# A change to a kernel

A Trainium2 kernel in Tile. Each change is traced through the code before it is run; then its result is given, and at the end why.

## The inputs

From the reference program:

~~~python
D_MODEL = 1024
BATCH = 1
SEQ = 512
DEPTH = 2
CTX_LEN = 256
GRID_W = 64
HEAD_DIM = 64
MIX_DIM = D_MODEL
NORM_EPS = 1e-6
RWKV_HEADS = D_MODEL // 4 // HEAD_DIM
RWKV_DIM = RWKV_HEADS * HEAD_DIM
RWKV_W_LORA = 64
RWKV_A_LORA = 64
RWKV_G_LORA = 128
RWKV_COLS = 3 * RWKV_DIM + 2 * RWKV_W_LORA + 2 * RWKV_A_LORA + RWKV_G_LORA
RWKV_GN_EPS = 64e-5
MLA_HEADS = D_MODEL // 2 // HEAD_DIM
MLA_NOPE = 64
MLA_ROPE = 32
MLA_V = HEAD_DIM
MLA_QK = MLA_NOPE + MLA_ROPE
MLA_Q_RANK = D_MODEL // 2
MLA_KV_RANK = D_MODEL // 4
MLA_DIM = MLA_HEADS * MLA_V
MLA_COLS = MLA_Q_RANK + MLA_KV_RANK + MLA_ROPE
Q_BLOCK = 128
ROPE_BASE = 10000.0
MLSTM_HEADS = D_MODEL // 4 // HEAD_DIM
MLSTM_QK = HEAD_DIM // 2
MLSTM_V = HEAD_DIM
MLSTM_DIM = MLSTM_HEADS * MLSTM_V
MLSTM_CHUNK = 64
GATE_SOFTCAP = 15.0
MLSTM_COLS = 2 * MLSTM_HEADS * MLSTM_QK + 2 * MLSTM_DIM + 4 * MLSTM_HEADS
IN_COLS = RWKV_COLS + MLA_COLS + MLSTM_COLS
FFN_HIDDEN = -(-8 * D_MODEL // (3 * 256)) * 256
~~~

The reference program's inputs, by name, type and shape:

~~~text
x: float32 [1, 512, 1024]
c: float32 [1, 1024]
ctx: float32 [1, 256, 1024]
c_ctx: float32 [1024]
mod_w: float32 [2, 1024, 6144]
mod_b: float32 [2, 6144]
norm1_g: float32 [2, 1024]
norm2_g: float32 [2, 1024]
w_in: float32 [2, 1024, 2736]
w_out: float32 [2, 1024, 1024]
ffn_w_in: float32 [2, 1024, 5632]
ffn_w_out: float32 [2, 2816, 1024]
rwkv_mu: float32 [2, 1152]
rwkv_w0: float32 [2, 2, 256]
rwkv_w2: float32 [2, 2, 64, 256]
rwkv_a0: float32 [2, 2, 256]
rwkv_a2: float32 [2, 2, 64, 256]
rwkv_g2: float32 [2, 128, 256]
rwkv_k_k: float32 [2, 256]
rwkv_k_a: float32 [2, 256]
rwkv_r_k: float32 [2, 4, 64]
rwkv_ln_g: float32 [2, 256]
rwkv_ln_b: float32 [2, 256]
mla_q_norm_g: float32 [2, 512]
mla_w_uq: float32 [2, 512, 768]
mla_kv_norm_g: float32 [2, 256]
mla_w_ukv: float32 [2, 256, 1024]
mla_q_qknorm_g: float32 [2, 96]
mla_k_qknorm_g: float32 [2, 96]
mlstm_conv_w: float32 [2, 3, 256]
mlstm_conv_b: float32 [2, 256]
mlstm_i_b: float32 [2, 2, 4]
mlstm_f_b: float32 [2, 2, 4]
mlstm_norm_g: float32 [2, 256]
~~~

## The kernel

This version passes the check below. Parts that the changes do not touch are left out, as marked.

~~~python
import math
from contextlib import ExitStack
from itertools import chain
import numpy as np
import concourse.bass as bass
import concourse.tile as tile
from concourse import mybir
from concourse._compat import with_exitstack
F32 = mybir.dt.float32
F32R = mybir.dt.float32r
I32 = mybir.dt.int32
AF = mybir.ActivationFunctionType
ALU = mybir.AluOpType
AX = mybir.AxisListType
PSUM = bass.MemoryType.PSUM
LZ = 3
GATES = 13
PACE = ((-1, 0), (-6, 2.8))
DRAM = bass.MemoryType.DRAM
P = 128
D = 1024
KD = D // P
TL, TC = 512, 256
T = TL + TC
NT = T // P
DEPTH = 2
FH = 2816
KF = FH // P
PARTS = (8, 7, 7)
EPS = 1e-6
GN_EPS = 64e-5
CDEC = 0.5 * math.exp(-0.5)
QK_SCALE = 96.0 ** -0.5
MAGIC = float(0x5F3759DF)
N_IN = 22
COLS = {}
# ... lines 37 to 42 left out
N_COL = _n
MOD_PE = [m for k in range(5) for m in (k, KD + k)]
MOD_DVE = [(0, m) for m in range(48) if m not in MOD_PE] + [(1, m) for m in range(48)]
FIRST = (0, 1, 2, 5, 3, 6, 4, 7)
def constants():
# ... lines 48 to 50 left out
    ident = np.eye(P, dtype=f)
# ... lines 52 to 63 left out
    c["c_maskn"] = np.tile(-0.5 * (s > t), (2, 1)).astype(f)
    lev = [(s // l == t // l) & (s % l < l // 2) & (t % l >= l // 2) for l in (32, 64)]
    c["c_lev"] = np.tile(np.stack(lev, 1), (2, 1, 1)).astype(f)
# ... lines 67 to 69 left out
    c["c_r64"] = np.tile((np.arange(256) % 64 != 0).astype(f), (P, 1))
# ... lines 71 to 80 left out
def pack(inp):
    f = np.float32
    a = {k: np.asarray(v) for k, v in inp.items()}
    o = {}
    def cm(w, width=P):
        *b, K, M = w.shape
        w = w.reshape(*b, K // P, P, M // width, width)
        n = len(b)
        return np.ascontiguousarray(w.transpose(*range(n), n + 2, n + 1, n, n + 3))
    def km(w):
        *b, K, M = w.shape
        n = len(b)
        return np.ascontiguousarray(w.reshape(*b, K // P, P, M).transpose(*range(n), n + 1, n, n + 2))
    o["xT"] = km(np.concatenate([a["x"][0], a["ctx"][0]], 0).T)
    o["cT"] = km(np.stack([a["c"][0], a["c_ctx"]], 1))
    mw = a["mod_w"]
    o["mod_p"] = cm(mw[0])[MOD_PE]
    o["mod_d"] = np.stack([np.ascontiguousarray(mw[l, :, m * P:m * P + P].T) for l, m in MOD_DVE])
    o["cB"] = np.broadcast_to(np.stack([a["c"][0], a["c_ctx"]], 0), (P, 2, D)).copy()
    w = a["w_in"]
    z = lambda n: np.zeros(w.shape[:2] + (n,), f)
    m0 = 1152 + 800
    w = np.concatenate([w[..., :1152], w[..., 1152:1920], w[..., 1920:1952], w[..., m0 + 768:m0 + 784], z(80),
                        w[..., m0:m0 + 768]], -1)
    o["w_in"] = cm(w)
    def heads(v, axis):
        s = v.shape
        v = v.reshape(*s[:axis], 2, 2, 64, *s[axis + 1:])
        return np.swapaxes(v, axis, axis + 1).reshape(s)
# ... lines 110 to 120 left out
    col = lambda v: v.reshape(DEPTH, -1, P).transpose(0, 2, 1)
# ... lines 122 to 128 left out
    row = np.concatenate([a["mla_q_qknorm_g"][:, 64:], a["mla_k_qknorm_g"][:, 64:], gb], 1)
# ... lines 130 to 137 left out
def trunk(ctx, tc, I, out, dbg=None):
    nc = tc.nc
    pe, ve, ac, gp, sp = nc.tensor, nc.vector, nc.scalar, nc.gpsimd, nc.sync
    cst = ctx.enter_context(tc.tile_pool(name="cst", bufs=1))
    wp = ctx.enter_context(tc.tile_pool(name="wp", bufs=2))
    hp = ctx.enter_context(tc.tile_pool(name="hp", bufs=8))
    sm = ctx.enter_context(tc.tile_pool(name="sm", bufs=2))
    dr = ctx.enter_context(tc.tile_pool(name="dr", bufs=1, space=DRAM))
    def dump(name, ap):
        if dbg is not None and name in dbg:
            gp.dma_start(out=dbg[name], in_=ap)
    def const(name, pool=None):
        t = (pool or cst).tile(list(I[name].shape), F32, name=name, tag=name, bufs=1)
        sp.dma_start(out=t, in_=I[name])
        return t
    cT = const("cT")
    modb = const("mod_b")
# ... lines 155 to 157 left out
    ident, flip = idj[:, 0], idj[:, 1]
    ones1, hsel = sel[:, 0:1], sel[:, 1:3]
    one128 = cst.tile([P, P], F32, name="one128")
    gp.memset(one128, 1.0)
    def col(l, name, j=0, n=1):
        a = COLS[name][0] + j
        return cols[:, l, a:a + n]
    def rsqrt(dst, src, w, tag):
        t = sm.tile([P, 24], F32, name="nwt" + tag, bufs=1)[:, :w]
        ve.tensor_scalar(dst.bitcast(I32), src.bitcast(I32), 1, None, ALU.logical_shift_right)
        ve.tensor_scalar(dst.bitcast(I32), dst.bitcast(I32), -1.0, MAGIC, ALU.mult, ALU.add)
        for _ in range(3):
            ve.tensor_tensor(t, dst, dst, ALU.mult)
            ve.scalar_tensor_tensor(t, t, -0.5, src, ALU.mult, ALU.mult)
            i = ve.scalar_tensor_tensor(dst, t, 1.5, dst, ALU.add, ALU.mult)
        return i
    def split(hi, lo, src, en=ve):
        ac.activation(hi, src, AF.Copy)
        return en.tensor_tensor(lo, src, hi.bitcast(F32), ALU.subtract)
    def weight(src, k, m, en=ve):
        raw = wp.tile([P, 1024], F32, name="wr", bufs=2)[:, :k * m].rearrange("p (k m) -> p k m", m=m)
        hi = wp.tile([P, 1024], F32R, name="wh", bufs=2)[:, :k * m].rearrange("p (k m) -> p k m", m=m)
        lo = wp.tile([P, 1024], F32R, name="wl", bufs=2)[:, :k * m].rearrange("p (k m) -> p k m", m=m)
        sp.dma_start(out=raw, in_=src)
        split(hi, lo, raw, en)
        return hi, lo
    def pages(n, order=None):
        t = {k: hp.tile([P, 2, T], F32R, name="hpage") for k in order or range(n)}
        return [(t[k][:, 0], t[k][:, 1]) for k in range(n)]
    def mm3(o, a, b, start, stop):
        pe.matmul(o, a[0], b[0], start=start, stop=False)
        pe.matmul(o, a[0], b[1], start=False, stop=False)
        pe.matmul(o, a[1], b[0], start=False, stop=stop)
    KORD = (0, 1, 6, 7, 2, 3, 4, 5)
    def spans(nt):
        return ((0, TL), (TL, nt)) if nt > TL else ((0, nt),)
    def gemm(pool, parts, act, ranges, order=None):
        kl = [(h, lo, j, k0 + j) for h, lo, k0 in parts for j in order or range(h.shape[1])]
        for a, b in ranges:
            ps = pool.tile([P, 512], F32, name="gm")[:, :b - a]
            for i, (h, lo, j, k) in enumerate(kl):
                for n, (x, y) in enumerate(((h, 0), (h, 1), (lo, 0))):
                    pe.matmul(ps, x[:, j], act[k][y][:, a:b], start=(i == 0 and n == 0),
                              stop=(i == len(kl) - 1 and n == 2))
            yield ps, a, b
    sc = cst.tile([P, KD, 2], F32, name="sc")
    ac.activation(sc, cT, AF.Tanh, scale=0.5)
    ve.scalar_tensor_tensor(sc, sc, 1.0, cT, ALU.add, ALU.mult)
    ve.tensor_scalar(sc, sc, 0.5, None, ALU.mult)
    mods = [cst.tile([P, 48, 2], F32, name=f"mod{l}") for l in range(DEPTH)]
    gains = [cst.tile([P, 2, KD, 2], F32, name=f"gain{l}") for l in range(DEPTH)]
    def mod_pe(k, wk, bufs, pool):
        ps = pool.tile([P, 512], F32, name="mps")[:, :4].rearrange("p (m s) -> p m s", s=2)
        for i in range(2):
            w = wk.tile([P, KD, P], F32, name="wm", bufs=bufs)
            sp.dma_start(out=w, in_=I["mod_p"][2 * k + i])
            for j in range(KD):
                mm = pe.matmul(ps[:, i], w[:, j], sc[:, j], start=(j == 0), stop=(j == KD - 1))
        m = slice(k, k + KD + 1, KD)
        ve.tensor_tensor(mods[0][:, m], ps, modb[:, 0, m].unsqueeze(2).to_broadcast([P, 2, 2]), ALU.add)
        gain(0, 0, k, k + 1)
        return mm
    def silu_rows(wk):
        cb = wk.tile([P, 2, D], F32, name="cB", bufs=1)
        t = wk.tile([P, 2, D], F32, name="cT2", bufs=1)
        sp.dma_start(out=cb, in_=I["cB"])
        ac.activation(t, cb, AF.Tanh, scale=0.5)
        for s in range(2):
            ve.scalar_tensor_tensor(cb[:, s], t[:, s], 1.0, cb[:, s], ALU.add, ALU.mult)
        return cb, t
    def mod_dve(l, m, cb, t, wk, bufs):
        w = wk.tile([P, D], F32, name="wm", bufs=bufs)
        md = sp.dma_start(out=w, in_=I["mod_d"][MOD_DVE.index((l, m))])
        for s in ((1, 0) if l == 0 or m < 16 else (0,)):
            ve.tensor_tensor_reduce(out=t[:, s], in0=w, in1=cb[:, s], scale=0.5, scalar=modb[:, l, m:m + 1],
                                    op0=ALU.mult, op1=ALU.add, accum_out=mods[l][:, m, s:s + 1])
        return md
    def gain(l, which, a=0, b=KD):
        n = 1 if l == DEPTH - 1 and which == 1 else 2
        s = mods[l][:, 24 * which + 8 + a:24 * which + 8 + b, :n]
        g = col(l, ("g1", "g2")[which], a, b - a).unsqueeze(2).to_broadcast([P, b - a, n])
        ve.scalar_tensor_tensor(gains[l][:, which, a:b, :n], s, 1.0, g, ALU.add, ALU.mult)
    def norm_stat(acc, X, k, a, b, tmp, en):
        if k == 0:
            ac.activation(acc[:, a:b], X[:, k, a:b], AF.Square)
        else:
            sq = tmp.tile([P, 512], F32, name="sq")[:, :b - a]
            ac.activation(sq, X[:, k, a:b], AF.Square)
            en.tensor_tensor(acc[:, a:b], acc[:, a:b], sq, ALU.add)
    def norm_scale(acc, rng, pm):
        a0 = rng[0][0]
        w = (rng[-1][1] - a0) // P
        ss = pm.tile([P, 512], F32, name="ss", bufs=1)
        for n in range(w):
            pe.matmul(ss[:, n:n + 1], acc[:, a0 + n * P:a0 + n * P + P], ones1, start=True, stop=True)
        rs = sm.tile([P, 8], F32, name="rs")[:, :w]
        ms = sm.tile([P, 8], F32, name="ms")[:, :w]
        ve.tensor_scalar(ms, ss[:, :w], 1.0 / D, EPS, ALU.mult, ALU.add)
        i = rsqrt(rs, ms, w, "n")
        out = []
        for a, b in rng:
            bc = pm.tile([P, 512], F32, name="psm")[:, :b - a]
            for n in range((b - a) // P):
                r = rs[:, (a - a0) // P + n:(a - a0) // P + n + 1]
                pe.matmul(bc[:, n * P:(n + 1) * P], r.to_broadcast([P, P]), ident, start=True, stop=True)
            out.append((bc, a, b))
        return out, i
    def norm_page(l, which, X, h, bc, k, a, b, tmp):
        s = int(a >= TL)
        u = tmp.tile([P, 512], F32, name="hu", bufs=3)[:, :b - a]
        ve.tensor_tensor(u, X[:, k, a:b], bc, ALU.mult)
        ac.activation(u, u, AF.Identity, bias=mods[l][:, 24 * which + k, s:s + 1],
                      scale=gains[l][:, which, k, s:s + 1])
        split(h[k][0][:, a:b], h[k][1][:, a:b], u, (ve, gp)[k % 2])
    zs = [dr.tile([N_IN - 8, P, T], F32, name=f"zs{l}") for l in range(DEPTH)]
    ktd = dr.tile([8, 96, T], F32, name="ktd")
    qtd = dr.tile([8, 96, T], F32, name="qtd")
    xs = dr.tile([P, KD, TL], F32, name="xs")
    def in_weight(l, m):
        return [(*weight(I["w_in"][l, m], KD, P), 0)]
    def pads(z):
        for i in (0, 513, 770):
            gp.memset(z[:, i:i + 1], 0.0)
    def shift(t, z, u, c, n):
        e = 769 if n > TL else 512
        ve.tensor_tensor(u[:, :e], z[:, 0:e], z[:, 2:e + 2], ALU.add)
        for a, b in ((0, TL), (TL, n)):
            if b > a:
                o = a + (a > 0)
                i = ve.scalar_tensor_tensor(t[:, a:b], u[:, o:o + b - a], c, t[:, a:b], ALU.mult, ALU.add)
        return i
    ORDER = ((4, 5, 0, 1, 2, 3), (5, 4, 3, 2, 1, 0))
    WK = [(p, j, slice(64 * j, 64 * j + 64), slice(64 - 64 * j, 128 - 64 * j)) for p in range(2) for j in range(2)]
    def joint(a0, a1):
        return bass.AP(tensor=a0.tensor, offset=a0.offset,
                       ap=[list(a0.ap[0]), [a1.offset - a0.offset, 2]] + [list(x) for x in a0.ap[1:]])
    def rwkv_in(l, ctx_out, h, rp, rq, tp, pm, pc, each):
        nt = T if ctx_out else TL
        der = rp.tile([P, 24], F32, name="der")
        hrow = const("c_hrow", tp)
        mu = col(l, "mu", 0, 9)
        ve.tensor_scalar(der[:, 0:9], mu, -1.0, 1.0, ALU.mult, ALU.add)
# ... lines 300 to 302 left out
        vt, yt = (rp.tile([P, 2, T], F32, name=n) for n in ("vt", "yt"))
        rr, kx, kk = (rq.tile([P, 2, T], F32, name=n) for n in ("rr", "kx", "kk"))
        wa = [q.tile([P, T], F32, name="wa") for q in (rp, rq)]
        vx = tp.tile([P, 2, T], F32, name="vx", bufs=1)
        dst = [rr[:, 0], rr[:, 1], kx[:, 0], kx[:, 1], vx[:, 0], vx[:, 1], *wa]
        ks, kr = (rp.tile([P, 24], F32, name=n) for n in ("ks", "kr"))
        vt = vt[:, :, :].rearrange("p a (n b) -> p (a n) b", b=256)
        def keys():
            ssk = pm.tile([P, 512], F32, name="psm")[:, :24].rearrange("p (n h) -> p n h", h=4)
            for p in range(2):
                sq = tp.tile([P, T], F32, name="zk")
                ac.activation(sq, kx[:, p], AF.Square, scale=col(l, "kk", p))
                for n in range(NT):
                    pe.matmul(ssk[:, n, 2 * p:2 * p + 2], sq[:, n * P:(n + 1) * P], hsel, start=True, stop=True)
            ve.tensor_scalar(ks, ssk.rearrange("p n h -> p (n h)"), 1e-24, None, ALU.max)
            rsqrt(kr, ks, 24, "r")
            krr = tp.tile([P, T], F32, name="zk")[:4]
            for a, b in ((0, 4), (4, 6)):
                pk = pm.tile([P, 512], F32, name="psm")
                for n in range(a, b):
                    pe.transpose(pk[:4, (n - a) * P:(n - a + 1) * P], kr[:, n * 4:n * 4 + 4], ident)
                ac.activation(krr[:, a * P:b * P], pk[:4, :(b - a) * P], AF.Copy)
            for p in range(2):
                for a, b in ((0, 512), (512, T)):
                    bc = pm.tile([P, 512], F32, name="psm")[:, :b - a]
                    pe.matmul(bc, hrow[:, p], krr[:, a:b], start=True, stop=True)
                    ve.scalar_tensor_tensor(kk[:, p, a:b], kx[:, p, a:b], col(l, "kk", p), bc, ALU.mult, ALU.mult)
        def values():
            for n in range(NT):
                ps = pm.tile([P, 512], F32, name="psm")
                for p in range(2):
                    pe.transpose(ps[:, p * P:(p + 1) * P], vx[:, p, n * P:(n + 1) * P], ident)
                ac.activation(vt[:, n], ps[:, :256], AF.Copy)
        for m in (2, 3, 4, 5, 6, 7, 0, 1):
            n = nt if m in (0, 1) else T
            z = tp.tile([P, 772], F32, name="zp")
            pads(z)
            t = dst[m]
            for ps, a, b in gemm(pc, in_weight(l, m), h, spans(n), None if l else FIRST):
                o = 1 if a == 0 else 2
                ac.activation(z[:, a + o:b + o], ps, AF.Copy)
                ac.activation(t[:, a:b], ps, AF.Copy, scale=der[:, m:m + 1])
            u = tp.tile([P, 772], F32, name="zu")
            i = shift(t, z, u, der[:, 9 + m:10 + m], n)
            if m == 6:
                ac.activation(t[:, :n], t[:, :n], AF.Tanh)
            each(i)
            if m == 3:
                keys()
# ... lines 352 to 354 left out
        bs = rp.tile([P, NT, 4], F32, name="bs")
        psb = pm.tile([P, 512], F32, name="psm")[:, :24].rearrange("p (n h) -> p n h", h=4)
        for p in range(2):
            rk = tp.tile([P, T], F32, name="zk")
# ... lines 359 to 364 left out
    def rwkv_scan(l, ctx_out, data, wk, rs, pm, pc):
        rr, kx, kk, vt, yt, wa, bs, der = data
        hw = wk.tile([P, 8], F32, name="hw", bufs=1)
        ve.tensor_scalar(hw, cols[:, l, COLS["w0"][0]:COLS["a0"][1]], 0.5, None, ALU.mult)
        lora = wk.tile([P, 2, 256], F32, name="lora", bufs=1)
# ... lines 370 to 372 left out
        S = rs.tile([P, 2, 2, 64], F32, name="st")
        gp.memset(S, 0.0)
        flat = lambda ap: ap.rearrange("p a b -> p (a b)")
        el = lambda: wk.tile([P, 2, 2, P], F32, name="el", bufs=4)
        q64 = lambda n, **k: wk.tile([P, 2, 2, 2, 64], F32, name=n, **k)
        f8 = lambda t: t[:, :, :, :, :].rearrange("p d a c b -> p (d a c) b")
        flat8 = lambda t: t[:, :, :, :, :].rearrange("p d a c b -> p (d a c b)")
        ps512 = lambda: pm.tile([P, 512], F32, name="psm")
        v8 = lambda t: t.rearrange("p (q b) -> p q b", b=64)
        b8 = lambda m: m.unsqueeze(1).to_broadcast([P, 8, 64])
        def prep(nd, has_y):
            tok = [slice(n * P, (n + 1) * P) for n in nd]
            both = lambda t: joint(t[:, :, tok[0]], t[:, :, tok[1]])
            def lowrank(i):
                t = el()
                ps = [ps512()[:, :256].rearrange("p (a t) -> p a t", a=2) for d in range(2)]
                for p in range(2):
                    for d in range(2):
                        hr = slice(64 * d, 64 * d + 64)
                        pe.matmul(ps[d][:, p], lora[hr, i, p * P:(p + 1) * P], wa[i][hr, tok[d]], start=True, stop=True)
                for d in range(2):
                    for p in range(2):
                        c = 4 * i + 2 * d + p
                        ac.activation(t[:, d, p], ps[d][:, p], AF.Tanh, scale=0.5, bias=hw[:, c:c + 1])
                return t
# ... lines 398 to 404 left out
            ex = wk.tile([P, 2, 2, 2, 65], F32, name="ex", bufs=1)
# ... lines 406 to 411 left out
            wl = rs.tile([P, 2, 2, 2], F32, name="wl", bufs=2)
# ... lines 413 to 423 left out
            pr = rs.tile([P, 2, 2, 2, 2, 64], F32, name="pr")
            kb = wk.tile([P, 2, 2, 2, 2, 64], F32, name="kb", bufs=1)
# ... lines 426 to 445 left out
            U = q64("ntr", bufs=1)
            ve.tensor_tensor(f8(U), pnv, b8(maskn), ALU.mult)
            nq = 2 if has_y else 1
            av = wk.tile([P, 2, 2, 2, 2, 64], F32, name="av", bufs=1)
            ar = rs.tile([P, 2, 2, 2, 2, 64], F32, name="ar")
# ... lines 451 to 464 left out
            kt = rs.tile([P, 2, 2, 2, 2, 64], F32, name="kt")
# ... lines 466 to 473 left out
            vu = rs.tile([P, 2, 2, 2, 2, 64], F32, name="vu")
# ... lines 475 to 478 left out
            x1 = rs.tile([P, 2, 2, 2, 64], F32, name="x1", bufs=1)
# ... lines 480 to 486 left out
            tb = lambda: wk.tile([P, 16, 2, 16], F32, name="tb", bufs=1)
# ... lines 488 to 491 left out
            N = wk.tile([P, 16, 16], F32, name="nb", bufs=1)
            X = wk.tile([P, 16, 16], F32, name="xb", bufs=1)
# ... lines 494 to 499 left out
            tm = wk.tile([P, 512], F32, name="iz", bufs=1)
# ... lines 501 to 506 left out
            W = wk.tile([P, 8, 8], F32, name="wb", bufs=1)
# ... lines 508 to 513 left out
            MT, M = q64("imt"), q64("im")
# ... lines 515 to 519 left out
            def each(x, y):
                o = pm.tile([P, 512], F32, name="inv")
                for q, (d, p, c) in enumerate(dpc):
                    a, b = (x, y) if not isinstance(x, tuple) else (x[d], y[d])
                    for j in range(2):
                        hr = slice(64 * j, 64 * j + 64)
                        i = pe.matmul(v8(o)[hr, q], a[hr, d, p, c], b[hr, d, p, c], start=True, stop=True)
                marks.append(i)
                return o
            pz = each(U, M)
            Z = q64("iz", bufs=1)
            ve.tensor_tensor(f8(Z), v8(pz), b8(lev[:, 0]), ALU.mult)
            p1, p2 = each(MT, Z), each(Z, MT)
            M2, MT2 = q64("im"), q64("imt")
            ve.tensor_tensor(flat8(M2), p1, flat8(M), ALU.add)
            ve.tensor_tensor(flat8(MT2), p2, flat8(MT), ALU.add)
            pz = each(U, M2)
            Z = q64("iz", bufs=1)
            ve.tensor_tensor(f8(Z), v8(pz), b8(lev[:, 1]), ALU.mult)
            p1 = each((MT2, Z), (Z, MT2))
            mf = rs.tile([P, 2, 2, 2, 64], F32, name="mf", bufs=1)
            for d, m in ((0, M2), (1, MT2)):
# ... lines 542 to 544 left out
        def scan(nd, has_y, pr, ar, kt, vu, x1, mf, wl):
# ... lines 546 to 549 left out
            for e in range(2):
                cd = (e, 1 - e)
                pA = pc.tile([P, 2, 2, 2, 64], F32, name="pA")
                pB = pc.tile([P, 2, 2, 2, 64], F32, name="pB")
                for d, p, j, hr in dpj:
                    pe.matmul(pA[hr, 0, d, p], pr[hr, d, p, cd[d], 0], S[hr, d, p], start=True, stop=True)
                xsb = rs.tile([P, 2, 2, 64], F32, name="xsb", bufs=1)
# ... lines 557 to 565 left out
                S2 = rs.tile([P, 2, 2, 64], F32, name="st")
# ... lines 567 to 580 left out
                S = S2
# ... lines 582 to 586 left out
    def rwkv_post(l, ctx_out, data, y, wk, pm):
        rr, kx, kk, vt, yt, wa, bs, der = data
        nn = (T if ctx_out else TL) // P
        g2 = wk.tile([P, 256], F32, name="g2", bufs=1)
        sp.dma_start(out=g2, in_=I["g2"][l])
        n_ = nn * P
        z = wk.tile([P, 772], F32, name="gz", bufs=1)
        pads(z)
        sp.dma_start(out=z[:, 1:513], in_=zs[l][0, :, 0:512])
# ... lines 596 to 601 left out
        u = wk.tile([P, 772], F32, name="gu", bufs=1)
# ... lines 603 to 606 left out
        half = lambda: wk.tile([P, 256], F32, name="ph", bufs=3)
        st = wk.tile([P, 3, NT, 4], F32, name="pst", bufs=1)
# ... lines 609 to 620 left out
        for n in range(nn):
# ... lines 622 to 628 left out
            py = pm.tile([P, 512], F32, name="bc")
            pgt = pm.tile([P, 512], F32, name="bc")
# ... lines 631 to 643 left out
    LAT_ONLY = (8, 9, 10, 11, 12, 16, 20, 21)
    def in_rest(l, ctx_out, h, krt, wk, pool, marks):
        for at, m in enumerate((15, 13, 14, 9, 10, 11, 12, 16, 17, 18, 19, 20, 21, 8)):
            if at == GATES:
                yield
            i = int(PACE[l][0] + PACE[l][1] * at)
            with behind(marks[i:i + 1] if i >= 0 else ()):
                in_tile(l, ctx_out, h, krt, wk, pool, m)
    def in_tile(l, ctx_out, h, krt, wk, pool, m):
        if True:
            n = TL if (not ctx_out and m in LAT_ONLY) else T
            for ps, a, b in gemm(pool, in_weight(l, m), h, spans(n)):
                z = wk.tile([P, 512], F32, name="ze", bufs=2)[:, :b - a]
# ... lines 657 to 660 left out
                pt = pool.tile([P, 512], F32, name="gm")[:, :(b - a) // P * 48].rearrange("p (n c) -> p n c", c=48)
# ... lines 662 to 664 left out
    def page(wk, l, m, n, tag, **kw):
        t = wk.tile([P, 772], F32, name=tag, **kw)[:, :n]
        sp.dma_start(out=t, in_=zs[l][m - 8, :, :n])
        return t
    def latent(l, tiles, gname, n, wk, pool):
        ss = pool.tile([P, 512], F32, name="gm")[:, :8]
        nn, K = n // P, len(tiles)
        parts = pages(K)
        acc = None
# ... lines 674 to 686 left out
        ms = sm.tile([P, 8], F32, name="ms")[:, :nn]
        rs = sm.tile([P, 8], F32, name="r" + gname, bufs=1)[:, :nn]
# ... lines 689 to 691 left out
    def mla_up(l, ctx_out, lat, wk, pm, krt):
        nq = T if ctx_out else TL
        (ckv, rkv), (cq, rq) = lat
        rope = const("c_rope", wk)
        rows = wk.tile([P, 64], F32, name="rows", bufs=1)
        sp.dma_start(out=rows, in_=I["rows"][:, l, 0:64])
        def up(act, wt, n, M):
            ps = pm.tile([P, 512], F32, name="up")[:, :M]
            for k in range(len(act)):
                mm3(ps, [x[:, n * P:(n + 1) * P] for x in act[k]], wt[k], k == 0, k == len(act) - 1)
            return ps
        def up_weight(name, K, a, b):
            wt = []
            for k in range(0, K, 2):
                hi, lo = weight(I[name][l, :, k:k + 2, a:b], 2, b - a)
                wt += [(hi[:, i], lo[:, i]) for i in range(2)]
            return wt
        rt = wk.tile([P, 2, 4, 64], F32, name="rt", bufs=1)
# ... lines 710 to 715 left out
        def rotate(t, i, n0, n1, H):
            m = min(n1, 4) - n0
            if m > 0:
                v, f = t[:, :m], rt[:, i, n0:n0 + m]
                b = wk.tile([P, 4, 4, 32], F32, name="rb", bufs=1)[:, :m, :H]
# ... lines 721 to 730 left out
        def by_channel(src, H, dst, n, h0):
            for a in range(0, H, 4):
                ps = pm.tile([P, 512], F32, name="bc")
                for h in range(4):
                    pe.transpose(ps[:96, h * P:(h + 1) * P], src[:, a + h], ident)
                t = wk.tile([96, 4, P], F32, name="stg", bufs=3)
                ac.activation(t, ps[:96, :512].rearrange("p (h b) -> p h b", b=P), AF.Copy)
                sp.dma_start(out=dst[h0 + a:h0 + a + 4, :, n * P:(n + 1) * P].rearrange("h c t -> c h t"), in_=t)
        def heads(act, r, wt, n0, n1, H, w, extra, dst, h0):
            t = wk.tile([P, 3, 8, 96], F32, name="kn")
            t = t[:, :, :, :].rearrange("p n h c -> p (n h) c")[:, :(n1 - n0) * H]
            t = t.rearrange("p (n h) c -> p n h c", h=H)
            st = wk.tile([P, 2, 24], F32, name="qst")[:, :, :(n1 - n0) * H]
            for n in range(n0, n1):
# ... lines 745 to 747 left out
                sq = wk.tile([P, 512], F32, name="ksq")[:, :H * w].rearrange("p (h b) -> p h b", b=w)
# ... lines 749 to 765 left out
        kr2 = wk.tile([P, NT, 1, 32], F32, name="kr2", bufs=1)
        ks = wk.tile([P, NT], F32, name="ks1", bufs=1)
        sq = wk.tile([P, 512], F32, name="ksq")[:, :NT * 32].rearrange("p (n c) -> p n c", c=32)
# ... lines 769 to 779 left out
        V = [hp.tile([P, NT, 256], F32, name="hpage") for _ in range(4)]
# ... lines 781 to 793 left out
    def mla_attend(l, ctx_out, y, V, wk, pm, pv):
        nq = T if ctx_out else TL
        psum = lambda: pm.tile([P, 512], F32, name="mx")
        qkg = const("qkg", wk)
        idr = wk.tile([P, P], F32R, name="idr", bufs=1)
        ac.activation(idr, ident, AF.Copy)
        def load(h):
            r = []
            for src, i, n in ((ktd, 1, T), (qtd, 0, nq)):
                t = wk.tile([96, T], F32, name="kq", bufs=2)[:, :n]
                sp.dma_start(out=t, in_=src[h, :, :n])
                hi, lo = (wk.tile([97, T], F32R, name=f"k{i}{j}")[:, :n] for j in range(2))
# ... lines 806 to 812 left out
        def maxima(kq, q0, q1, k0):
            kh, kl, qh, ql = kq
            w = q1 - q0
            mr = wk.tile([P, 4], F32R, name="mr")
            for n in range(q0, q1):
                ps = pm.tile([P, 1024], F32, name="mx", bufs=1)
# ... lines 819 to 824 left out
            pt = pm.tile([P, 512], F32, name="pt")
# ... lines 826 to 829 left out
        def attend(h, kq, q0, q1, k0):
            kh, kl, qh, ql = kq
            w, qs = (q1 - q0) * P, slice(q0 * P, q1 * P)
            po = pv.tile([P, 512], F32, name="po")
            kts = range(k0 // P, NT)
            for kt in kts:
                ks = slice(kt * P, (kt + 1) * P)
                ps = pv.tile([P, 512], F32, name="st")[:, :w]
# ... lines 838 to 840 left out
                e = wk.tile([P, 512], F32, name="pe", bufs=4)
# ... lines 842 to 847 left out
            row = wk.tile([P, 512], F32, name="row")[o:o + 1, :w]
            ac.activation(row, po[o:o + 1, :w], AF.Copy)
            pd = pm.tile([P, 512], F32, name="pt")
            for n in range(q1 - q0):
                pe.transpose(pd[:, n:n + 1], row[:, n * P:(n + 1) * P], one128[o:o + 1, 0:1])
            r = wk.tile([P, 4], F32, name="rden")
            ve.reciprocal(r[:, :q1 - q0], pd[:, :q1 - q0])
            bc = pm.tile([P, 512], F32, name="pt")
# ... lines 856 to 862 left out
        for _ in maxima(kq, *ranges[0]):
# ... lines 864 to 877 left out
    def gates(l, krt, Q, wk, pool):
        psum = lambda: pool.tile([P, 512], F32, name="gm")
        room = [wk.tile([P, 772], F32, name="lz", bufs=LZ) for _ in range(2)]
        used = [0, 0]
        def small(i, *s):
            n = math.prod(s)
            t = room[i][:, used[i]:used[i] + n]
            used[i] += n
            if len(s) == 1:
                return t
            names = "abcd"[:len(s)]
            return t.rearrange(f"p ({' '.join(names)}) -> p {' '.join(names)}", **dict(zip(names, s)))
        gb = wk.tile([P, 16], F32, name="gb", bufs=1)
        sp.dma_start(out=gb, in_=I["rows"][:, l, 64:80])
        cap = small(0, NT, 16)
        ve.tensor_tensor(cap, krt[:, :, 32:48], gb.unsqueeze(1).to_broadcast([P, NT, 16]), ALU.add)
        ac.activation(cap, cap, AF.Tanh, scale=1.0 / 15)
        c5 = cap.rearrange("p n (d g h) -> p n g d h", d=2, g=2)
        G = small(0, NT, 2, 8)
# ... lines 897 to 901 left out
        ac.activation(l4, l4, AF.Ln, bias=1.0)
# ... lines 903 to 910 left out
        pt = psum()
        for g in range(2):
            pe.transpose(pt[:48, g * P:(g + 1) * P], st[:, g].rearrange("p n h -> p (n h)"), ident)
        R = NT * 8
# ... lines 915 to 920 left out
        pr = psum()
        for i, t in enumerate((b, ml)):
            pe.matmul(pr[0:1, R * i:R * i + R], t[:, P - 1:P], ident[0:R, 0:R], start=True, stop=True)
        row = sm.tile([1, 3 * R], F32, name="grow", bufs=1)
# ... lines 925 to 931 left out
        mi = sm.tile([P, 1], F32, name="gmi", bufs=1)[:R]
# ... lines 933 to 939 left out
        pt = psum()
# ... lines 941 to 950 left out
    def conv(l, nt, wk):
        qk = hp.tile([P, 2, T], F32, name="hpage")
        for j in range(2):
            n = nt if j == 0 else T
            z = wk.tile([P, 772], F32, name="lz", bufs=LZ)
# ... lines 956 to 971 left out
    def mlstm(l, ctx_out, y, qk, wk, pm, Q):
        nt = T if ctx_out else TL
        ng = wk.tile([P, 2], F32, name="ng", bufs=1)
# ... lines 975 to 983 left out
        kt = wk.tile([P, NT, P], F32, name="mkt", bufs=1)
        va = wk.tile([P, NT, 4, 65], F32, name="mva", bufs=1)
        gp.memset(va[:, :, :, 64:65], 1.0)
        vz = [page(wk, l, 18 + j, T, "mz") for j in range(2)]
        for n in range(NT):
            ps = pm.tile([P, 512], F32, name="psm")
# ... lines 990 to 994 left out
        hs = hp.tile([P, NT, 256], F32, name="hpage")
        seen = set()
        C = []
        for d in range(2):
            c = wk.tile([P, 4, 65], F32, name=f"C{d}", bufs=1)
            gp.memset(c, 0.0)
            C.append(c)
        def chunk(d, i, n):
# ... lines 1003 to 1005 left out
            pbn = pm.tile([P, 512], F32, name="psm")
            pb = pbn[:, :P]
            sb = wk.tile([P, 4, 32], F32, name="sb", bufs=1)
# ... lines 1009 to 1011 left out
            so = wk.tile([P, 1], F32, name="so")
            ve.tensor_copy(so, pb[:, end:end + 1])
            if has_y:
                qd = wk.tile([P, P], F32, name="qd")
                ve.tensor_tensor(qd, q[:, tok], pb, ALU.mult)
                pss = pm.tile([P, 512], F32, name="psm")
                pbg = pm.tile([P, 512], F32, name="psm")
                qz = wk.tile([P, 4, P], F32, name="m4", bufs=3)
# ... lines 1020 to 1025 left out
                s = wk.tile([P, 4, P], F32, name="m4", bufs=3)
                ve.tensor_tensor(s, pss.rearrange("p (h t) -> p h t", t=P),
                                 tri[:, d].unsqueeze(1).to_broadcast([P, 4, P]), ALU.mult)
                x = wk.tile([P, 4, P], F32, name="m4", bufs=3)
# ... lines 1030 to 1039 left out
                r = wk.tile([P, 4, 1], F32, name="mr")
# ... lines 1041 to 1045 left out
                if n in seen:
                    t = wk.tile([P, 4, 64], F32, name="m1")
# ... lines 1048 to 1054 left out
            kd = wk.tile([P, 4, 32], F32, name="kd4", bufs=1)
            gp.tensor_tensor(kd, kt[:, n].rearrange("p (h b) -> p h b", b=32),
                             Q[:, 3, i, c4].unsqueeze(2).to_broadcast([P, 4, 32]), ALU.mult)
            pc = pm.tile([P, 512], F32, name="psm")[:, :260].rearrange("p (h b) -> p h b", b=65)
            pe.matmul(pc.rearrange("p h b -> p (h b)"), kd[:, :, :].rearrange("p h b -> p (h b)"),
                      va[:, n].rearrange("p h b -> p (h b)"), start=True, stop=True)
            cl = wk.tile([P, 4, 65], F32, name="cl", bufs=1)
            ve.tensor_tensor(cl, pc, qsel[:, :].unsqueeze(2).to_broadcast([P, 4, 65]), ALU.mult)
            ve.scalar_tensor_tensor(C[d], C[d], so, cl, ALU.mult, ALU.add)
        def finish(ns):
            st = wk.tile([P, 2, 8], F32, name="mst")
            for i, n in enumerate(ns):
                sq = wk.tile([P, 256], F32, name="m1")
# ... lines 1068 to 1071 left out
            for i, n in enumerate(ns):
                hv = hs[:, n].rearrange("p (h b) -> p h b", b=64)
                ve.tensor_tensor(hv, hv, st[:, 1, 4 * i:4 * i + 4].unsqueeze(2).to_broadcast([P, 4, 64]), ALU.mult)
                ps = pm.tile([P, 512], F32, name="psm")
# ... lines 1076 to 1086 left out
    def residual(l, which, X, m, ps, a, b):
        s = int(a >= TL)
        return ve.scalar_tensor_tensor(X[:, m, a:b], ps, mods[l][:, 24 * which + 16 + m, s:s + 1], X[:, m, a:b],
                                       ALU.mult, ALU.add)
    def xload(X, l):
        for k in range(KD):
            if l == 0:
                sp.dma_start(out=X[:, k], in_=I["xT"][:, k])
            else:
                sp.dma_start(out=X[:, k, :TL], in_=xs[:, k])
    def pool(name, bufs=2, side="left", space=None):
        kw = {"space": space} if space is not None else {"side": side}
        return tc.tile_pool(name=name, bufs=bufs, reuse_waits="tile", **kw)
    def behind(marks):
        st = ExitStack()
        for i in marks:
            st.enter_context(tc.issue_after(i.ins))
        return st
    early = ExitStack()
    xm = early.enter_context(pool("xm"))
    with pool("x0") as xp, pool("p0", 2, space=PSUM) as pm:
        X = xp.tile([P, KD, T], F32, name="X", bufs=1)
        acc = xp.tile([P, T], F32, name="acc", bufs=1)
        h = pages(KD, FIRST)
        for k in FIRST[:2]:
            mod_pe(k, xp, 12, pm)
        cb, t = silu_rows(xm)
        xload(X, 0)
        kbs = const("c_kb")
        r64 = const("c_r64")
        mask = const("c_mask")
        maskn = const("c_maskn")
        lev = const("c_lev")
        pmk = const("c_pmk")
        for k in range(KD):
            for a, b in spans(T):
                norm_stat(acc, X, k, a, b, xp, ve)
        bcs, i = norm_scale(acc, spans(T), pm)
        for k in FIRST:
            if k >= 5:
                with tc.issue_after(i.ins):
                    for m in (k, KD + k):
                        md = mod_dve(0, m, cb, t, xp, 12)
                gain(0, 0, k, k + 1)
            elif k >= 2:
                mm = mod_pe(k, xp, 12, pm)
            for bc, a, b in bcs:
                norm_page(0, 0, X, h, bc, k, a, b, xp)
    marks = (md, mm)
    todo = [(0, m) for m in range(16, 48)] + [(1, m) for m in range(48)]
    def mod_some(n, wk, bufs, ins):
        with tc.issue_after(ins.ins):
            for _ in range(min(n, len(todo))):
                mod_dve(*todo.pop(0), cb, t, wk, bufs)
    for l in range(DEPTH):
        ctx_out = l < DEPTH - 1
        nt = T if ctx_out else TL
        krt = sm.tile([P, NT, 48], F32, name="krt", bufs=1)
        Q = sm.tile([P, 5, NT, 8], F32, name="Q", bufs=1)
        rstack, mstack = ExitStack(), ExitStack()
        rp = rstack.enter_context(pool(f"rp{l}", 1, "right"))
        with pool(f"pm{l}", 2, space=PSUM) as pm, pool(f"pc{l}", 1, space=PSUM) as pc, \
                pool(f"pt{l}", 2, space=PSUM) as pgm, pool(f"rq{l}", 1, "right") as rq:
            with pool(f"tp{l}") as tp, behind(marks if l == 0 else ()):
                data = rwkv_in(l, ctx_out, h, rp, rq, tp, pm, pgm, lambda i: mod_some(2 if l == 0 else 0, xm, 4, i))
            early.close()
            with pool(f"rs{l}") as rs, pool(f"rg{l}") as wk:
                marks = rwkv_scan(l, ctx_out, data, wk, rs, pm, pc)
                for _ in in_rest(l, ctx_out, h, krt, rp, pgm, marks):
# ... lines 1156 to 1158 left out
        y = mstack.enter_context(pool(f"y{l}", 1)).tile([P, KD, T], F32, name="y")
        wm = rstack.enter_context(pool(f"ml{l}", 2, "right"))
        with pool(f"pb{l}", 4, space=PSUM) as psb, pool(f"pu{l}", 2, space=PSUM) as pm, \
# ... lines 1162 to 1164 left out
            V = mla_up(l, ctx_out, lat, wk, pm, krt)
# ... lines 1166 to 1169 left out
        with ExitStack() as st:
            xp = st.enter_context(pool(f"x{l + 1}", 1, "right"))
            X = xp.tile([P, KD, T], F32, name="X")
            xload(X, l)
            tmp = st.enter_context(pool(f"ft{l}", 2, "right"))
            pm = st.enter_context(pool(f"ps{l}", 2, space=PSUM))
            pgm = st.enter_context(pool(f"pf{l}", 5, space=PSUM))
            if l == 0:
                cb, t = silu_rows(tmp)
            yh = pages(KD, KORD)
            for k in KORD:
                split(yh[k][0][:, :nt], yh[k][1][:, :nt], y[:, k, :nt])
            mstack.close()
            fp = st.enter_context(pool(f"f{l}", 2, "right"))
            def add(which, get, act, order, each, after=None):
                if after is not None:
                    rng = spans(nt) if nt > TL else ((0, 256), (256, 512))
                    acc = tmp.tile([P, T], F32, name="acc", bufs=1)
# ... lines 1188 to 1218 left out
            for part, size in enumerate(PARTS):
                hid = []
                for j in range(k0, k0 + size):
                    wg = [(*weight(I["ffn_in"][l, j, 0], KD, P), 0)]
                    wu = [(*weight(I["ffn_in"][l, j, 1], KD, P), 0)]
                    hh = fp.tile([P, 2, T], F32R, name="hid", bufs=PARTS[0])
                    for (pgt, a, b), (pup, _, _) in zip(gemm(pgm, wg, h, spans(nt)), gemm(pgm, wu, h, spans(nt))):
                        t2 = fp.tile([P, 512], F32, name="ft")[:, :b - a]
# ... lines 1227 to 1231 left out
                    mod_some(2, tmp, 3, hl)
                def done(m, ins):
                    if l == DEPTH - 1 and part == len(PARTS) - 1:
                        sp.dma_start(out=out[:, m], in_=X[:, m, :TL])
                    elif part < 2:
                        mod_some(1, tmp, 3, ins)
# ... lines 1238 to 1248 left out
def kernel(**inputs):
# ... lines 1250 to 1253 left out
    ins = {n: nc.dram_tensor(f"in_{n}", a.shape, mybir.dt.from_np(a.dtype), kind="ExternalInput").ap()
           for n, a in arrays.items()}
    out = nc.dram_tensor("out_0", (P, KD, TL), F32, kind="ExternalOutput").ap()
# ... lines 1257 to 1262 left out
~~~

## The check

Each version is built for the chip and then run in the instruction-level simulator with its race detector on. The run must end, and the outputs must be finite and agree with the reference within bounds. A version can fail by a data race, a semaphore race, a deadlock, NaN or inf, wrong values, a read of memory that it has not written, or a refusal by the build. The simulator fills memory that was never written with NaN and refuses most reads of bytes that still belong to an earlier tile. Tile gives a tile its slot at its first write; tiles of one tag take their slots in the order in which the code first writes them, while other ready work may be reordered; a deadlock over slots is found when the kernel is built. The race detector takes semaphore waits and drains, with what follows from them, as order. Queue order serves between TensorE's matmuls and transposes, except in the row-tile case below; on another engine it does not order a compute instruction's write after an earlier compute instruction's read, whatever the distance. It also counts as data races, when nothing orders them, two engines on one PSUM bank and 32-partition quadrant, reads included; two matmuls from different row tiles of one tiling mode into one bank and quadrant; and two Pool instructions in which different Q7 cores both read or both write the same 16 partitions, the cores being counted from each operand's start partition. A wait on an engine's compute instruction covers its earlier compute instructions. Most reads of SBUF or PSUM bytes last written under another tensor's name are refused, padding included.

## Change 1, to the kernel above

~~~diff
--- before.py
+++ after.py
@@ -15,7 +15,8 @@
 PSUM = bass.MemoryType.PSUM
 LZ = 3
 GATES = 13
-PACE = ((-1, 0), (-6, 2.8))
+AHEAD = 3
+PACE = ((-1, 0), (-1, 0))
 DRAM = bass.MemoryType.DRAM
 P = 128
 D = 1024
@@ -94,9 +95,9 @@
     o["xT"] = km(np.concatenate([a["x"][0], a["ctx"][0]], 0).T)
     o["cT"] = km(np.stack([a["c"][0], a["c_ctx"]], 1))
     mw = a["mod_w"]
-    o["mod_p"] = cm(mw[0])[MOD_PE]
+    mp = mw[0].reshape(D, 48, P)[:, MOD_PE].reshape(D, len(MOD_PE) // 2, 2 * P)
+    o["mod_p"] = np.stack([km(mp[:, k]) for k in range(len(MOD_PE) // 2)])
     o["mod_d"] = np.stack([np.ascontiguousarray(mw[l, :, m * P:m * P + P].T) for l, m in MOD_DVE])
-    o["cB"] = np.broadcast_to(np.stack([a["c"][0], a["c_ctx"]], 0), (P, 2, D)).copy()
     w = a["w_in"]
     z = lambda n: np.zeros(w.shape[:2] + (n,), f)
     m0 = 1152 + 800
@@ -200,6 +201,15 @@
                     pe.matmul(ps, x[:, j], act[k][y][:, a:b], start=(i == 0 and n == 0),
                               stop=(i == len(kl) - 1 and n == 2))
             yield ps, a, b
+    def gemm_both(pools, ws, act, order):
+        o = [[(f()[:, :b - a], a, b) for f, (a, b) in zip(fs, spans(T))] for fs in pools]
+        for i, k in enumerate(order):
+            for ps, ((h, lo, _),) in zip(o, ws):
+                for n, (x, y) in enumerate(((h, 0), (h, 1), (lo, 0))):
+                    for p, a, b in ps:
+                        pe.matmul(p, x[:, k], act[k][y][:, a:b], start=(i == 0 and n == 0),
+                                  stop=(i == KD - 1 and n == 2))
+        return o
     sc = cst.tile([P, KD, 2], F32, name="sc")
     ac.activation(sc, cT, AF.Tanh, scale=0.5)
     ve.scalar_tensor_tensor(sc, sc, 1.0, cT, ALU.add, ALU.mult)
@@ -207,29 +217,36 @@
     mods = [cst.tile([P, 48, 2], F32, name=f"mod{l}") for l in range(DEPTH)]
     gains = [cst.tile([P, 2, KD, 2], F32, name=f"gain{l}") for l in range(DEPTH)]
     def mod_pe(k, wk, bufs, pool):
-        ps = pool.tile([P, 512], F32, name="mps")[:, :4].rearrange("p (m s) -> p m s", s=2)
+        w = wk.tile([P, KD, 2 * P], F32, name="wm", bufs=bufs)
+        sp.dma_start(out=w, in_=I["mod_p"][k])
+        pt = pool.tile([P, 512], F32, name="mps", bufs=2)
+        pr = pt[0:2, 0:2 * P]
+        for j in range(KD):
+            pe.matmul(pr, sc[:, j], w[:, j], start=(j == 0), stop=(j == KD - 1))
+        row = wk.tile([2, 2 * P], F32, name="mrow")
+        ve.tensor_copy(row, pr)
+        ps = pt[:, 256:260].rearrange("p (m s) -> p m s", s=2)
         for i in range(2):
-            w = wk.tile([P, KD, P], F32, name="wm", bufs=bufs)
-            sp.dma_start(out=w, in_=I["mod_p"][2 * k + i])
-            for j in range(KD):
-                mm = pe.matmul(ps[:, i], w[:, j], sc[:, j], start=(j == 0), stop=(j == KD - 1))
+            mm = pe.transpose(ps[:, i], row[:, i * P:(i + 1) * P], ident[0:2, 0:2])
         m = slice(k, k + KD + 1, KD)
         ve.tensor_tensor(mods[0][:, m], ps, modb[:, 0, m].unsqueeze(2).to_broadcast([P, 2, 2]), ALU.add)
         gain(0, 0, k, k + 1)
         return mm
-    def silu_rows(wk):
+    def silu_rows(wk, pm):
         cb = wk.tile([P, 2, D], F32, name="cB", bufs=1)
         t = wk.tile([P, 2, D], F32, name="cT2", bufs=1)
-        sp.dma_start(out=cb, in_=I["cB"])
-        ac.activation(t, cb, AF.Tanh, scale=0.5)
         for s in range(2):
-            ve.scalar_tensor_tensor(cb[:, s], t[:, s], 1.0, cb[:, s], ALU.add, ALU.mult)
+            for j in range(0, KD, 4):
+                ps = pm.tile([P, 512], F32, name="psm")
+                for i in range(4):
+                    pe.transpose(ps[:, i * P:(i + 1) * P], sc[:, j + i, s:s + 1].to_broadcast([P, P]), ident)
+                ac.activation(cb[:, s, j * P:(j + 4) * P], ps, AF.Copy)
         return cb, t
     def mod_dve(l, m, cb, t, wk, bufs):
-        w = wk.tile([P, D], F32, name="wm", bufs=bufs)
+        w = wk.tile([P, D], F32, name="wd", bufs=bufs)
         md = sp.dma_start(out=w, in_=I["mod_d"][MOD_DVE.index((l, m))])
         for s in ((1, 0) if l == 0 or m < 16 else (0,)):
-            ve.tensor_tensor_reduce(out=t[:, s], in0=w, in1=cb[:, s], scale=0.5, scalar=modb[:, l, m:m + 1],
+            ve.tensor_tensor_reduce(out=t[:, s], in0=w, in1=cb[:, s], scale=1.0, scalar=modb[:, l, m:m + 1],
                                     op0=ALU.mult, op1=ALU.add, accum_out=mods[l][:, m, s:s + 1])
         return md
     def gain(l, which, a=0, b=KD):
@@ -244,10 +261,10 @@
             sq = tmp.tile([P, 512], F32, name="sq")[:, :b - a]
             ac.activation(sq, X[:, k, a:b], AF.Square)
             en.tensor_tensor(acc[:, a:b], acc[:, a:b], sq, ALU.add)
-    def norm_scale(acc, rng, pm):
+    def norm_scale(acc, rng, pm, tag="ss", bufs=1):
         a0 = rng[0][0]
         w = (rng[-1][1] - a0) // P
-        ss = pm.tile([P, 512], F32, name="ss", bufs=1)
+        ss = pm.tile([P, 512], F32, name=tag, bufs=bufs)
         for n in range(w):
             pe.matmul(ss[:, n:n + 1], acc[:, a0 + n * P:a0 + n * P + P], ones1, start=True, stop=True)
         rs = sm.tile([P, 8], F32, name="rs")[:, :w]
@@ -291,7 +308,7 @@
     def joint(a0, a1):
         return bass.AP(tensor=a0.tensor, offset=a0.offset,
                        ap=[list(a0.ap[0]), [a1.offset - a0.offset, 2]] + [list(x) for x in a0.ap[1:]])
-    def rwkv_in(l, ctx_out, h, rp, rq, tp, pm, pc, each):
+    def rwkv_in(l, ctx_out, h, rp, rq, tp, pm, pc, early, each):
         nt = T if ctx_out else TL
         der = rp.tile([P, 24], F32, name="der")
         hrow = const("c_hrow", tp)
@@ -326,7 +343,8 @@
                 for a, b in ((0, 512), (512, T)):
                     bc = pm.tile([P, 512], F32, name="psm")[:, :b - a]
                     pe.matmul(bc, hrow[:, p], krr[:, a:b], start=True, stop=True)
-                    ve.scalar_tensor_tensor(kk[:, p, a:b], kx[:, p, a:b], col(l, "kk", p), bc, ALU.mult, ALU.mult)
+                    i = ve.scalar_tensor_tensor(kk[:, p, a:b], kx[:, p, a:b], col(l, "kk", p), bc, ALU.mult, ALU.mult)
+            return i
         def values():
             for n in range(NT):
                 ps = pm.tile([P, 512], F32, name="psm")
@@ -338,7 +356,7 @@
             z = tp.tile([P, 772], F32, name="zp")
             pads(z)
             t = dst[m]
-            for ps, a, b in gemm(pc, in_weight(l, m), h, spans(n), None if l else FIRST):
+            for ps, a, b in early.get(m) or gemm(pc, in_weight(l, m), h, spans(n), None if l else FIRST):
                 o = 1 if a == 0 else 2
                 ac.activation(z[:, a + o:b + o], ps, AF.Copy)
                 ac.activation(t[:, a:b], ps, AF.Copy, scale=der[:, m:m + 1])
@@ -346,9 +364,11 @@
             i = shift(t, z, u, der[:, 9 + m:10 + m], n)
             if m == 6:
                 ac.activation(t[:, :n], t[:, :n], AF.Tanh)
-            each(i)
             if m == 3:
-                keys()
+                i = keys()
+                each(i)
+            if m != 2:
+                each(i)
             if m == 5:
                 values()
         nn = nt // P
@@ -529,11 +549,11 @@
             pz = each(U, M)
             Z = q64("iz", bufs=1)
             ve.tensor_tensor(f8(Z), v8(pz), b8(lev[:, 0]), ALU.mult)
-            p1, p2 = each(MT, Z), each(Z, MT)
+            p1 = each(MT, Z)
             M2, MT2 = q64("im"), q64("imt")
             ve.tensor_tensor(flat8(M2), p1, flat8(M), ALU.add)
-            ve.tensor_tensor(flat8(MT2), p2, flat8(MT), ALU.add)
             pz = each(U, M2)
+            ve.transpose(flat8(MT2), flat8(M2))
             Z = q64("iz", bufs=1)
             ve.tensor_tensor(f8(Z), v8(pz), b8(lev[:, 1]), ALU.mult)
             p1 = each((MT2, Z), (Z, MT2))
@@ -1108,30 +1128,34 @@
         X = xp.tile([P, KD, T], F32, name="X", bufs=1)
         acc = xp.tile([P, T], F32, name="acc", bufs=1)
         h = pages(KD, FIRST)
-        for k in FIRST[:2]:
-            mod_pe(k, xp, 12, pm)
-        cb, t = silu_rows(xm)
         xload(X, 0)
-        kbs = const("c_kb")
-        r64 = const("c_r64")
-        mask = const("c_mask")
-        maskn = const("c_maskn")
-        lev = const("c_lev")
-        pmk = const("c_pmk")
+        cb, t = silu_rows(xm, pm)
         for k in range(KD):
             for a, b in spans(T):
                 norm_stat(acc, X, k, a, b, xp, ve)
-        bcs, i = norm_scale(acc, spans(T), pm)
-        for k in FIRST:
-            if k >= 5:
-                with tc.issue_after(i.ins):
-                    for m in (k, KD + k):
-                        md = mod_dve(0, m, cb, t, xp, 12)
-                gain(0, 0, k, k + 1)
-            elif k >= 2:
-                mm = mod_pe(k, xp, 12, pm)
-            for bc, a, b in bcs:
-                norm_page(0, 0, X, h, bc, k, a, b, xp)
+        bcs, i = norm_scale(acc, spans(T), pm, "mps", 2)
+        for at in range(KD + AHEAD):
+            if at < KD:
+                k = FIRST[at]
+                if k >= 5:
+                    with tc.issue_after(i.ins):
+                        for m in (k, KD + k):
+                            md = mod_dve(0, m, cb, t, xp, 4)
+                    gain(0, 0, k, k + 1)
+                else:
+                    mm = mod_pe(k, xp, 4, pm)
+            if at == 1:
+                w23 = [in_weight(0, m) for m in (2, 3)]
+            if at >= AHEAD:
+                k = FIRST[at - AHEAD]
+                for bc, a, b in bcs:
+                    norm_page(0, 0, X, h, bc, k, a, b, xp)
+    kbs = const("c_kb")
+    r64 = const("c_r64")
+    mask = const("c_mask")
+    maskn = const("c_maskn")
+    lev = const("c_lev")
+    pmk = const("c_pmk")
     marks = (md, mm)
     todo = [(0, m) for m in range(16, 48)] + [(1, m) for m in range(48)]
     def mod_some(n, wk, bufs, ins):
@@ -1147,8 +1171,14 @@
         rp = rstack.enter_context(pool(f"rp{l}", 1, "right"))
         with pool(f"pm{l}", 2, space=PSUM) as pm, pool(f"pc{l}", 1, space=PSUM) as pc, \
                 pool(f"pt{l}", 2, space=PSUM) as pgm, pool(f"rq{l}", 1, "right") as rq:
+            both = {}
+            if l == 0:
+                gm = lambda: pgm.tile([P, 512], F32, name="gm")
+                pab = [lambda n=n: pc.tile([P, 2, 2, 2, 64], F32, name=n)[:, :, :, :, :].rearrange(
+                    "p a b c d -> p (a b c d)") for n in ("pA", "pB")]
+                both = dict(zip((2, 3), gemm_both(((gm, gm), pab), w23, h, FIRST)))
             with pool(f"tp{l}") as tp, behind(marks if l == 0 else ()):
-                data = rwkv_in(l, ctx_out, h, rp, rq, tp, pm, pgm, lambda i: mod_some(2 if l == 0 else 0, xm, 4, i))
+                data = rwkv_in(l, ctx_out, h, rp, rq, tp, pm, pgm, both, lambda i: mod_some(2 if l == 0 else 0, xm, 4, i))
             early.close()
             with pool(f"rs{l}") as rs, pool(f"rg{l}") as wk:
                 marks = rwkv_scan(l, ctx_out, data, wk, rs, pm, pc)
@@ -1175,7 +1205,7 @@
             pm = st.enter_context(pool(f"ps{l}", 2, space=PSUM))
             pgm = st.enter_context(pool(f"pf{l}", 5, space=PSUM))
             if l == 0:
-                cb, t = silu_rows(tmp)
+                cb, t = silu_rows(tmp, pm)
             yh = pages(KD, KORD)
             for k in KORD:
                 split(yh[k][0][:, :nt], yh[k][1][:, :nt], y[:, k, :nt])
~~~

### Trace

1. Inventory, in diff order.
 - `AHEAD = 3`; `PACE` for layer 1 becomes `(-1, 0)`.
 - `pack`: `mod_p` becomes five [P, 8, 256] blocks; `cB` is gone.
 - `gemm_both`: four PSUM accumulators, two weights.
 - `mod_pe`: `wm` is 8 KiB, one `mps` bank holds `pr` and `ps`, new tile `mrow`.
 - `silu_rows`: built from `sc` by PE; `mod_dve` uses tag `wd` and scale 1.0.
 - `norm_scale`: tag and bufs become parameters.
 - `rwkv_in`: `early`, `keys` returns `i`, `each` calls move.
 - Inverse: `p2` is replaced by `ve.transpose`.
 - Opening: reordered, consts moved, `w23` made early.
 - Layer 0 calls `gemm_both` on `gm`, `pA`, `pB`; the later `silu_rows` gets `pm`.

2. PACE. `i = int(PACE[l][0] + PACE[l][1] * at)` gives -1 for every `at`, so `behind(())` adds no edge. The marks gave scheduling order only; Tile tracks data through `zs`, `krt` and the pools. Layer 0 ran this way already, on the same tags and pools. The shorter `marks` list (one `each` fewer) is indexed nowhere now. The interior of `in_tile` is partly left out.

3. Packing. `mw[0]` is [1024, 6144]; reshape to (1024, 48, 128), pick 10, reshape to (1024, 5, 256). `MOD_PE` is 0,8,1,9,..., so block k holds columns of m = k, then m = 8 + k. `km` gives [128, 8, 256], matching `w` [P, KD, 2 * P]. `k` reaches `mod_pe` only as 0,1,2,3,4, inside the five. The printed user of `I["cB"]` was `silu_rows`, which no longer reads it.

4. `mod_pe` arithmetic. `pe.matmul(pr, sc[:, j], w[:, j], ...)`: stationary [128, 2], moving [128, 256], output [2, 256], j = 0 starts, j = 7 stops. `row` is [2, 256] and is fully written by `tensor_copy`. Transposing [2, 128] against `ident[0:2, 0:2]` gives [128, 2], channel by stream, at columns 256..257 and 258..259. i = 0 is m = k, i = 1 is m = k + 8, as `slice(k, k + KD + 1, KD)` expects.

5. Do the two uses of one `mps` bank collide or destroy a sum? PE matmuls, DVE copy, PE transposes, DVE add form a chain: the transposes read `row`, which the copy writes from `pr`. So PE does not write while DVE reads. The Trainium skill's PSUM page says a first matmul clears bits, not data, over the bank; `pr` is complete and copied by then, and the transposes accumulate nothing. The two transposes share the K = 2 row position, so row tiles do not differ between them, and the `pr` group is finished through DVE. `row` has K = 2; both operands start at partition 0. Legal.

6. Slots in `p0`: `mps` 2 plus `psm` 2, four banks of eight. `ss` is now the first `mps` tenant and is read by one `tensor_scalar`. `silu_rows` takes four `psm` turns before the two `bcs` tiles, each emptied by an ACT copy. The two `bcs` tiles hold both slots until the last `norm_page`, but no further `psm` is asked for in that pool. No cycle.

7. `silu_rows` values. The stationary is `sc[:, j+i, s:s+1].to_broadcast([P, P])`; the product with `ident` puts `sc[n]` in every row at column n. Channel (j+i)*128 + n matches `mod_d`'s free axis. `sc` already contains 0.5·(tanh+1)·c, whereas the old `cb` lacked the half; scale 1.0 compensates. Broadcast as stationary appears in `norm_scale` too, with zero element step along the free axis and dim 0 whole. `t` is now first written by `tensor_tensor_reduce(out=t[:, s]...)` and is not read.

8. Opening loop with `AHEAD`. at = 0: `mod_pe(0)`; at = 1: `mod_pe(1)` and `w23`; at = 2: `mod_pe(2)`; at = 3: `mod_dve(0, 5)`, `(0, 13)`, then page FIRST[0] = 0; at = 7: DVE columns for 7, page FIRST[4] = 3; at = 10: page FIRST[7] = 7. Every gain is written three trips before its page. Pages are first written in order FIRST, as `pages(KD, FIRST)` allots. `md` is set by k = 7, `mm` by k = 4, before `marks`. `i` is not reassigned in the loop. The moved consts still live in `cst` and are bound in `trunk` before the scan.

9. Space: old `wm` 12 × 4096 = 49152 bytes; new `wm` 4 × 8192 + `wd` 4 × 4096 = 49152. `mrow` adds 2 × 1024 bytes plus any padding. The growth is small and `cst` cannot be totalled from the printed lines. In `xm` and `tmp`, `wd` takes `wm`'s place at the same size.

10. `gemm_both`. `w23[0]` is a one-entry list, so `((h, lo, _),)` unpacks. o[0] takes two `gm` slots, o[1] takes `pA` and `pB`, 512 floats each. Banks: `pm` psm and inv 4, `pc` 2, `pgm` 2, total 8. Trip 0, k = 0: three products per span, start on n = 0 only. Trip 7, k = 7, n = 2 stops. Each group has its own bank, so one group's start does not clear another's bits.

11. Could slots deadlock? `w23` fills both `wh` and both `wl` slots; no other `weight` is called until m = 4 in `rwkv_in`, after all `gemm_both` matmuls. The third `gm` (m = 4) waits on ACT copies of m = 2, which precede it. Scan's `pA` follows the m = 3 copies. The `behind(marks)` edges point to opening instructions that depend on nothing later.

12. `each`. m = 2: none; m = 3: two calls; six others: one each. Eight calls of two columns, 16 as before, all before `early.close()`. `keys` returns its last DVE instruction, of the kind `issue_after` received before.

13. The DVE transpose. The Vector page of the Trainium skill says it transposes 32×32 blocks independently, not a full matrix. Is MT2 then wrong for 64×64? `Z` is masked by `lev[:, 0]`, which requires s//32 == t//32. `M` at this point inverts the 16-wide blocks, so `M·Z` and `M2 = p1 + M` vanish outside the diagonal 32-blocks. Blockwise transposition leaves zero blocks in place and transposes the others: exactly M2's transpose, equal to the removed `p2 + MT` in exact arithmetic. 64-wide groups begin at multiples of 32 in both axes. M's construction is left out, but the algorithm needs this block form.

14. Operands of that transpose: [128, 512] fp32 SBUF to SBUF, both sides divisible by 32, distinct tags `im` and `imt`. Tile orders it after the DVE add and before `each((MT2, Z), (Z, MT2))`. Whether fp32 is accepted, the Trainium skill does not say explicitly.

15. Layer 0's later `silu_rows(tmp, pm)`: `ps0` has `psm` 2 and `ss` 1, `pf0` has 5 `gm`: eight banks. The tag already exists there, so nothing is added.

16. Weighing: no printed line yields a fault. The riskiest access is `ve.transpose(flat8(MT2), flat8(M2))`, closed by the `lev[:, 0]` mask confining M2 to 32-blocks. Remaining doubt: fp32 legality there and unseen space. The forecast is a pass.

Verdict before the run: it passes the check (chance of passing: 79 in 100).

### Result

The version passed the check.

## Why change 1 passed

A near version read memory that it had not written, or went out of bounds:

~~~text
RuntimeError: Attempt to read data for sbuf tensor mod0_85 (id: 13) accessed memory that's partially uninitialized
~~~

From that version to this one:

~~~diff
--- before.py
+++ after.py
@@ -17,5 +17,5 @@
 GATES = 13
 AHEAD = 3
-PACE = ((-1, 0), (-6, 2.8))
+PACE = ((-1, 0), (-1, 0))
 DRAM = bass.MemoryType.DRAM
 P = 128
@@ -344,5 +344,6 @@
                     bc = pm.tile([P, 512], F32, name="psm")[:, :b - a]
                     pe.matmul(bc, hrow[:, p], krr[:, a:b], start=True, stop=True)
-                    ve.scalar_tensor_tensor(kk[:, p, a:b], kx[:, p, a:b], col(l, "kk", p), bc, ALU.mult, ALU.mult)
+                    i = ve.scalar_tensor_tensor(kk[:, p, a:b], kx[:, p, a:b], col(l, "kk", p), bc, ALU.mult, ALU.mult)
+            return i
         def values():
             for n in range(NT):
@@ -364,8 +365,9 @@
             if m == 6:
                 ac.activation(t[:, :n], t[:, :n], AF.Tanh)
+            if m == 3:
+                i = keys()
+                each(i)
             if m != 2:
                 each(i)
-            if m == 3:
-                keys()
             if m == 5:
                 values()
~~~

The place where it could most easily have broken is the count of `mod_some` calls in layer 0's `rwkv_in`. The `todo` list starts at `(0, 16)`, and each call of `each` pops two columns.

The loop order is `(2, 3, 4, 5, 6, 7, 0, 1)`. `if m != 2: each(i)` drops the call for m = 2. Under `if m == 3`, `i = keys()` and `each(i)` restore it. So m = 3 calls twice and six others once: eight calls, 16 columns, 16 to 31 of `mods[0]`, as in the kernel before the change.

The near version has `if m != 2: each(i)` but no second call at m = 3. That gives seven calls and 14 columns, 16 to 29, so every later pop comes two columns late. The other line that differs, `PACE`, changes only layer 1's `behind` edges in `in_rest`, which pop nothing from `todo`. Its message names `mod0_85` as partially uninitialized, which fits a reader placed before the last pops.

The message does not name the reader. With `which` = 1, `norm_page` reads bias column `24 + k` (24 to 31), `gain` reads columns 32 to 39 and `residual` reads 40 to 47; which of them read too early is not shown, since the calls inside `add` are left out.

The rule comes from the code and the message: a column that `mod_dve` writes must be written before its reader in program order, because Tile orders a reader behind only those writes that the code has already issued.

The trace in hindsight. Step 12 decided it: "Eight calls of two columns, 16 as before" recounts correctly and is the count that the near version lost. It stopped short of naming the columns, 16 to 31, and their readers, and step 16 ranked the DVE transpose as riskiest instead. The pass settles, for build and simulator, the open doubts about fp32 in `ve.transpose` and about unseen space; a chip run of that transpose was not run. Step 13 rested on the left-out construction of `M`, step 9 on `cst` tiles that are not all printed, and step 2 on a partly left-out `in_tile`.

To carry over. When a change skips or moves calls that feed a work list through `pop`, recount the total popped before each later reader, and name the columns that the count must cover.
